# MLP weight staging with one load of the fourth block per quad, the squared scale moved to ScalarE, and an earlier probability copy in attention

A Trainium2 kernel in raw Bass, reviewed for correctness before it was run.

## The reference

~~~python
import math
import jax, jax.numpy as jnp
from jax import lax
import numpy as np
D_MODEL = 2048
BATCH = 1
SEQ = 512
DEPTH = 1
DEC_BATCH = 8
DEC_SEQ = 4
PAST_LEN = 4096
PAGE_SIZE = 128
N_MEM = 256
POOL_WIDTH = D_MODEL // 2
CONV_WIDTH = D_MODEL - POOL_WIDTH
POOL_WINDOWS = (2, 4, 8, 16)
N_POOL_GROUPS = len(POOL_WINDOWS)
POOL_GC = POOL_WIDTH // N_POOL_GROUPS
POOL_BUF = max(POOL_WINDOWS) - 1
CONV_K = 3
CONV_BUF = CONV_K - 1
N_CONV_HEADS = 8
IN_COLS = POOL_WIDTH + 3 * CONV_WIDTH
N_XHEADS = 4
XHEAD_DIM = D_MODEL // N_XHEADS
D_FF = 4 * D_MODEL
EPS = 1e-6
kernel_name = "hymba_pool_conv_memxattn_step"
def _rms(x, g):
    xf = x.astype(jnp.float32)
    y = xf * lax.rsqrt(jnp.mean(xf * xf, axis=-1, keepdims=True) + EPS)
    return (y * g.astype(jnp.float32)).astype(x.dtype)
def _pool_mixer(u_prev, u, pos0, w_pool, pool_scale):
    Bn, L, _ = u.shape
    ext = jnp.concatenate([u_prev, u], axis=1).astype(jnp.float32)
    cs = jnp.concatenate([jnp.zeros((Bn, 1, POOL_WIDTH), jnp.float32),
                          jnp.cumsum(ext, axis=1)], axis=1)
    end = cs[:, POOL_BUF + 1:POOL_BUF + 1 + L]
    pos = pos0 + jnp.arange(L)
    outs = []
    for g, w in enumerate(POOL_WINDOWS):
        sl = slice(g * POOL_GC, (g + 1) * POOL_GC)
        start = cs[:, POOL_BUF + 1 - w:POOL_BUF + 1 - w + L, sl]
        count = jnp.minimum(w, pos + 1).astype(jnp.float32)[None, :, None]
        mean = (end[..., sl] - start) / count
        d = (mean - u[..., sl].astype(jnp.float32)).astype(u.dtype)
        outs.append(jnp.einsum('blc,cd->bld', d, w_pool[g]))
    y = jnp.concatenate(outs, axis=-1) * pool_scale
    new_prev = jnp.concatenate([u_prev, u], axis=1)[:, -POOL_BUF:]
    return y, new_prev
def _conv_mixer(conv_prev, bg, cg, v, conv_w):
    L = v.shape[1]
    z = cg * v
    ext = jnp.concatenate([conv_prev, z], axis=1)
    c = conv_w[0] * ext[:, 0:L] + conv_w[1] * ext[:, 1:L + 1] + conv_w[2] * ext[:, 2:L + 2]
    return bg * c, ext[:, -CONV_BUF:]
def _mem_kv(mem, g_mem, w_k, w_v):
    m = _rms(mem, g_mem)
    Bn = mem.shape[0]
    k = (m @ w_k).reshape(Bn, N_MEM, N_XHEADS, XHEAD_DIM)
    v = (m @ w_v).reshape(Bn, N_MEM, N_XHEADS, XHEAD_DIM)
    return k, v
def _cross_attn(h, k, v, w_q, w_o):
    Bn, L, _ = h.shape
    q = (h @ w_q).reshape(Bn, L, N_XHEADS, XHEAD_DIM)
    s = jnp.einsum('blhd,bmhd->bhlm', q, k).astype(jnp.float32) / math.sqrt(XHEAD_DIM)
    p = jax.nn.softmax(s, axis=-1).astype(h.dtype)
    o = jnp.einsum('bhlm,bmhd->blhd', p, v).reshape(Bn, L, D_MODEL)
    return o @ w_o
def _layer(x, mem_k, mem_v, pool_prev, conv_prev, pos0,
           norm_mix, w_in, w_pool, pool_scale, conv_w, w_out,
           norm_attn, w_q, w_o, norm_mlp, w_up, w_down):
    h = _rms(x, norm_mix)
    proj = h @ w_in
    u = proj[..., :POOL_WIDTH]
    bg = proj[..., POOL_WIDTH:POOL_WIDTH + CONV_WIDTH]
    cg = proj[..., POOL_WIDTH + CONV_WIDTH:POOL_WIDTH + 2 * CONV_WIDTH]
    v = proj[..., POOL_WIDTH + 2 * CONV_WIDTH:]
    ya, new_pool = _pool_mixer(pool_prev, u, pos0, w_pool, pool_scale)
    yb, new_conv = _conv_mixer(conv_prev, bg, cg, v, conv_w)
    x = x + jnp.concatenate([ya, yb], axis=-1) @ w_out
    x = x + _cross_attn(_rms(x, norm_attn), mem_k, mem_v, w_q, w_o)
    hm = _rms(x, norm_mlp) @ w_up
    x = x + jnp.square(jax.nn.relu(hm)) @ w_down
    return x, new_pool, new_conv
def setup_inputs(seed: int = 0) -> dict:
    key = jax.random.key(seed)
    ks = jax.random.split(key, 24)
    f = jnp.float32
    n = lambda k, shape, s: jax.random.normal(k, shape, f) * s
    return {
        "x_prompt": n(ks[0], (BATCH, SEQ, D_MODEL), 1.0),
        "x_sample": n(ks[1], (DEC_BATCH, DEC_SEQ, D_MODEL), 1.0),
        "mem_prompt": n(ks[2], (BATCH, N_MEM, D_MODEL), 1.0),
        "cache_mem_k": n(ks[3], (DEPTH, DEC_BATCH, N_MEM, N_XHEADS, XHEAD_DIM), 1.0),
        "cache_mem_v": n(ks[4], (DEPTH, DEC_BATCH, N_MEM, N_XHEADS, XHEAD_DIM), 1.0),
        "state_pool": n(ks[5], (DEPTH, DEC_BATCH, POOL_BUF, POOL_WIDTH), 1.0),
        "state_conv": n(ks[6], (DEPTH, DEC_BATCH, CONV_BUF, CONV_WIDTH), 1.0),
        "norm_mix": 1.0 + n(ks[7], (DEPTH, D_MODEL), 0.05),
        "w_in": n(ks[8], (DEPTH, D_MODEL, IN_COLS), D_MODEL ** -0.5),
        "w_pool": n(ks[9], (DEPTH, N_POOL_GROUPS, POOL_GC, POOL_GC), POOL_GC ** -0.5),
        "pool_scale": 1.0 + n(ks[10], (DEPTH, POOL_WIDTH), 0.05),
        "conv_w": n(ks[11], (DEPTH, CONV_K, CONV_WIDTH), CONV_K ** -0.5),
        "w_out": n(ks[12], (DEPTH, D_MODEL, D_MODEL), D_MODEL ** -0.5),
        "norm_attn": 1.0 + n(ks[13], (DEPTH, D_MODEL), 0.05),
        "norm_mem": 1.0 + n(ks[14], (DEPTH, D_MODEL), 0.05),
        "w_q": n(ks[15], (DEPTH, D_MODEL, D_MODEL), D_MODEL ** -0.5),
        "w_k": n(ks[16], (DEPTH, D_MODEL, D_MODEL), D_MODEL ** -0.5),
        "w_v": n(ks[17], (DEPTH, D_MODEL, D_MODEL), D_MODEL ** -0.5),
        "w_o": n(ks[18], (DEPTH, D_MODEL, D_MODEL), D_MODEL ** -0.5),
        "norm_mlp": 1.0 + n(ks[19], (DEPTH, D_MODEL), 0.05),
        "w_up": n(ks[20], (DEPTH, D_MODEL, D_FF), D_MODEL ** -0.5),
        "w_down": n(ks[21], (DEPTH, D_FF, D_MODEL), D_FF ** -0.5),
        "norm_final": 1.0 + n(ks[22], (D_MODEL,), 0.05),
    }
def reference(x_prompt, x_sample, mem_prompt, cache_mem_k, cache_mem_v, state_pool, state_conv,
              norm_mix, w_in, w_pool, pool_scale, conv_w, w_out,
              norm_attn, norm_mem, w_q, w_k, w_v, w_o,
              norm_mlp, w_up, w_down, norm_final):
    xp, xs = x_prompt, x_sample
    pool_p, conv_p, memk_p, memv_p, pool_s, conv_s = [], [], [], [], [], []
    for l in range(DEPTH):
        lw = (norm_mix[l], w_in[l], w_pool[l], pool_scale[l], conv_w[l], w_out[l],
              norm_attn[l], w_q[l], w_o[l], norm_mlp[l], w_up[l], w_down[l])
        mk, mv = _mem_kv(mem_prompt, norm_mem[l], w_k[l], w_v[l])
        zp = jnp.zeros((xp.shape[0], POOL_BUF, POOL_WIDTH), xp.dtype)
        zc = jnp.zeros((xp.shape[0], CONV_BUF, CONV_WIDTH), xp.dtype)
        xp, npool, nconv = _layer(xp, mk, mv, zp, zc, 0, *lw)
        pool_p.append(npool); conv_p.append(nconv); memk_p.append(mk); memv_p.append(mv)
        xs, spool, sconv = _layer(xs, cache_mem_k[l], cache_mem_v[l], state_pool[l], state_conv[l],
                                  PAST_LEN, *lw)
        pool_s.append(spool); conv_s.append(sconv)
    y_prompt = _rms(xp, norm_final)
    y_sample = _rms(xs, norm_final)
    return (y_prompt, y_sample,
            jnp.stack(pool_p), jnp.stack(conv_p), jnp.stack(memk_p), jnp.stack(memv_p),
            jnp.stack(pool_s), jnp.stack(conv_s))
_drawn_inputs = setup_inputs
def setup_inputs(seed=0):
    import zlib
    import numpy as np
    out = dict(_drawn_inputs(seed))
    spreads = {}
    factors = {'norm_attn': 8.0}
    for name, (base, spread) in spreads.items():
        noise = np.random.default_rng([zlib.crc32(name.encode()), seed]).standard_normal(out[name].shape)
        drawn = base * np.exp(spread * noise) if base else spread * noise
        out[name] = __import__('jax').numpy.asarray(drawn.astype(out[name].dtype))
    for name, factor in factors.items():
        out[name] = (out[name] * factor).astype(out[name].dtype)
    return out
~~~

## The kernel before

This version passed the check below.

Parts that the change does not touch are left out, as marked.

~~~python
import concourse.bass as bass
from concourse import mybir
from contextlib import ExitStack, contextmanager
F32 = mybir.dt.float32
F32R = mybir.dt.float32r
ACT = mybir.ActivationFunctionType
ALU = mybir.AluOpType
AX = mybir.AxisListType
ds = bass.ds
P = 128
D = 2048
KT = D // P
SEQ, NB, DEC = 512, 8, 4
SAMPLE = NB * DEC
TOK = SEQ + SAMPLE
HALF = TOK // 2
CH = 8
MEM = 256
HEADS, HT = 4, 4
HD = HT * P
FF_CHUNKS = 8
WINDOWS = (16, 8, 4, 2)
PAD = 16
POOL_LINE = PAD + SEQ + NB * (PAD + DEC)
POOL_KEEP = 15
CPAD = 2
CONV_LINE = CPAD + SEQ + NB * (CPAD + DEC)
EPS = 1e-6
SCALE = float(HD) ** -0.5
RING = 4
UNIT = 1024
MEM_PIECES = ((0, 2), (2, 4), (4, 8), (8, 12), (12, 16))
G_MIX, G_ATTN, G_MEM, G_MLP, G_FINAL = (KT * n for n in range(5))
POOL_SCALE = 5 * KT
CONV_W = POOL_SCALE + CH
ONES = CONV_W + 3 * CH
IDENT = ONES + P
INV = IDENT + P
OWN = INV + PAD
PARAMS = OWN + 2 * SAMPLE
PHASES = [
# ... lines 42 to 60 left out
COUNTS = ("units", "tiles", "rounded", "values", "b", "a", "squares")
# ... lines 62 to 68 left out
START, TOTAL = starts()
UNITS = TOTAL["units"]
GROUPS = 4
SETS = 4
TURNS = 12
MLP = START["up_0"]["units"]
QUADS = 32
PRODUCTS = 7
SLOT_OF = (2, 3, 0, 1, 2, 3, 0)
FREED_BY = (3, 3, 3, 7, 4, 4, 4)
SOURCE_OF = (0, 1, 0, 4, 2, 1, 3)
SUM_OF = {2: 3, 3: 1, 4: 2, 5: 4}
STAGED_AT = (0, 1, 4, 5, 3, 2, 6)
HK = CH // 2
LAST = ((0, 0), (1, 0), (1, 1), (0, 1))
LAST_ORDER = (0, 1, 2, 4, 6, 3, 5)
ORDER = [p // 2 + CH * (p % 2) for p in range(KT)]
RELU_AT = (7, 4, 5, 6)
# ... lines 87 to 92 left out
class Steps:
# ... lines 94 to 103 left out
    @contextmanager
    def loop(self, first, last, each):
        before = self.base + self.n
        with self.eng.Fori(first, last) as i:
# ... lines 108 to 111 left out
def build(nc, weights, x_t, mem_t, params, cache_k, cache_v, pool_state, conv_state,
          y_t, k_t, v_out, pool_new, conv_new):
    ctx = ExitStack()
    with ctx:
# ... lines 116 to 123 left out
        A = at("inner_a", [P, KT, 2, TOK], F32R, a_at)
        B = at("inner_b", [P, CH, 2, TOK], F32R, b_at)
        MEMS = at("mem_split", [P, KT, 2, MEM], F32R, b_at)
        Q = at("queries", [P, KT, TOK], F32, b_at)
        a_half = a_at + CH * 2 * TOK * 4
        MEM_RAW = at("mem_raw", [P, KT, MEM], F32, a_half)
        x_at = room(KT * TOK * 4)
        X = at("residual", [P, KT, TOK], F32, x_at)
        RAW = at("unit_raw", [P, RING, UNIT], F32, room(RING * UNIT * 4))
        WHI = at("unit_high", [P, RING, UNIT], F32R, room(RING * UNIT * 4))
        WLO = at("unit_low", [P, RING, UNIT], F32R, room(RING * UNIT * 4))
        PAR = at("par", [P, PARAMS], F32, room(PARAMS * 4))
        RSTD_AT = room(TOK * 4)
        RSTD = at("rstd", [P, TOK], F32, RSTD_AT)
        SUMS = at("square_sums", [P, TOK], F32, room(TOK * 4))
        RSTDM = at("rstd_mem", [P, MEM + 2], F32, room((MEM + 2) * 4))
        t_at = room(5 * POOL_LINE * 4)
        TA, TB, TC, TD, TE = (at(f"temp_{n}", [P, POOL_LINE], F32, t_at + n * POOL_LINE * 4) for n in range(5))
        PSTATE = at("pool_state_in", [P, 2, NB * PAD], F32, room(2 * NB * PAD * 4))
        PNEW = at("pool_new_out", [P, 2, (NB + 1) * POOL_KEEP], F32, room(2 * (NB + 1) * POOL_KEEP * 4))
        CSTATE = at("conv_state_in", [P, CH, NB * CPAD], F32, room(CH * NB * CPAD * 4))
        cnew_at = room(CH * (NB + 1) * CPAD * 4)
        CNEW = at("conv_new_out", [P, CH, (NB + 1) * CPAD], F32, cnew_at)
        ROWMAX, NEGMAX, ROWSUM, ROWINV = (
            at(name, [P, 12], F32, room(48)) for name in ("row_max", "row_negmax", "row_sum", "row_inv"))
        assert place[0] <= nc.sbuf_usable_end, place[0]
        KV = at("kv_heads", [P, 2, UNIT], F32, a_half)
        CACHE_A = at("cache_ring_a", [P, 2, GROUPS, 512], F32, a_half + 8192)
        PTH = at("probs_turned_high", [P, 2, SEQ], F32R, a_half + 24576)
        PS = at("sample_probs_turned", [P, 2, 2, P], F32, a_half + 28672)
        OS = at("sample_out", [P, 2, HD], F32, a_half + 30720)
# ... lines 155 to 163 left out
        SUMW = at("unit_sum", [P, UNIT], F32, misc_at)
        UP_P1, UP_P6 = X[:, 0, 0:HALF], X[:, 1, 0:HALF]
        PARTIAL = at("partial", [P, 2, HALF], F32, x_at + 8 * TOK * 4)
        SCALE2 = X[:, 2:4, 0:HALF]
        XS = [X[:, 0:2, HALF:TOK], X[:, 2:4, HALF:TOK]]
        HM = at("hidden", [P, CH, HALF], F32, x_at + 4 * TOK * 4)
        SUM0 = at("unit_sum_first", [P, UNIT], F32, t_at + 2 * POOL_LINE * 4)
        STAGE = at("hidden_staged", [P, PRODUCTS, 2, HALF], F32R, x_at + 19584)
        STAGE_END = at("hidden_staged_last", [P, PRODUCTS, 2, HALF], F32R, slots_at[PRODUCTS - 1])
        SQ = at("squares_two", [P, 2, 2, TOK], F32, a_at)
        SQSUM = at("squares_sum", [P, 2, TOK], F32, a_at + 8704)
        RSTDF = at("rstd_final", [P, TOK], F32, a_at + 13056)
        FA, FB, FC = (at(f"final_{n}", [P, TOK], F32, a_at + 15232 + n * TOK * 4) for n in range(3))
        SCALE_E = at("scale_eps", [P, 2, HALF], F32, a_at + 30464)
        SQL = at("squares_last", [P, 4, 2, HALF], F32, a_at + 21760)
        x_kept = nc.dram_tensor("residual_kept", (KT, P, TOK), F32, kind="Internal").ap()
        scale_kept = nc.dram_tensor("scale_kept", (P, 2, HALF), F32, kind="Internal").ap()
        hidden7 = nc.dram_tensor("hidden_kept", (FF_CHUNKS, PRODUCTS, P, HK, 2, HALF), F32, kind="Internal").ap()
        CACHE_T = at("cache_ring_t", [P, 2, GROUPS, 512], F32, t_at)
        CACHE_LOW = at("cache_low_a", [P, SETS, GROUPS, 512], F32, a_at)
        CACHE_B = at("cache_low_b", [P, 2, GROUPS, 512], F32, b_at)
        PROBS = at("probs", [P, 12, MEM], F32, t_at)
        KEYS = at("keys_even", [P, UNIT], F32, t_at + 12288)
        PTL = at("probs_turned_low", [P, 2, SEQ], F32R, t_at + 12288)
        assert cnew_at - t_at >= 16384 and CH * 2 * TOK * 4 >= 34816
        M = ctx.enter_context(nc.psum_tensor("psum_main", [P, 4, 512], F32))
        S = ctx.enter_context(nc.psum_tensor("psum_side", [P, 4, 512], F32))
        def sem(name):
            return ctx.enter_context(nc.semaphore(name))
# ... lines 193 to 261 left out
        negmax_ready = sem("negmax_ready")
        exps = sem("exps")
        probs_ready = sem("probs_ready")
        turned = sem("turned")
        turned_out = sem("turned_out")
        turned_high = sem("turned_high")
        values_high = sem("values_high")
        values_split = sem("values_split")
        os_copied = sem("os_copied")
        pv_done = sem("pv_done")
        dve_steps = sem("dve_steps")
        block = ctx.enter_context(nc.Block())
        def stage(n):
            return STAGE if n < QUADS - 1 else STAGE_END
        def halves(ap):
            return ap.rearrange("p (a b) -> p a b", a=2)
        def pool_map_out(c):
            return (M, S)[c // 2 % 2][:, 2 * (c % 2):2 * (c % 2) + 2, 0:HALF]
        def turned_at(item):
            return item % 2
        def key_place(n):
            return (CACHE_T if n < 2 * SETS else CACHE_A)[:, n % 2]
        def value_place(g, m):
            if g == 0:
                return CACHE_LOW[:, m] if m < SETS else (CACHE_A if m < SETS + 2 else CACHE_B)[:, m % 2]
# ... lines 287 to 295 left out
        def _(sp):
            def load(turn, s):
                sp.dma_start(RAW[:, s, :], weights[turn * RING + s]).then_inc(raw_loaded[s], 16)
            mem_v = mem_t.rearrange("(k p) m -> p k m", p=P)
            load(0, 0)
# ... lines 301 to 310 left out
            for u in range(first // RING * RING, MLP):
                sp.wait_ge(split_ready, u + 1 - RING)
                source = u if u < first else first + ORDER[u - first]
                sp.dma_start(RAW[:, u % RING, :], weights[source]).then_inc(raw_loaded[u % RING], 16)
            def blocks(q):
                if q < QUADS:
# ... lines 317 to 323 left out
                return tuple(w[:, :, n:n + 512] for w in (first, second) for n in (0, 512))
            def into(q, tile):
                return tile if q < QUADS else tile.rearrange("p (u n) -> p u n", u=2)
            for q in range(2 * QUADS):
                w11, w12, w21, w22 = blocks(q)
                if q == 0:
                    sp.wait_ge(split_ready, MLP - 3)
                    sp.dma_start(into(q, RAW[:, 2, :]), w21).then_inc(mlp_raw[2], 16)
                    sp.wait_ge(psum_free, START["o_proj_1"]["tiles"] + 1)
                    sp.dma_start(into(q, SUM0[:, :]), w22).then_inc(mlp_raw[4], 16)
                    sp.wait_ge(split_ready, MLP - 1)
                    sp.dma_start(into(q, RAW[:, 0, :]), w11).then_inc(mlp_raw[0], 16)
                    sp.wait_ge(split_ready, MLP)
                    sp.dma_start(into(q, RAW[:, 1, :]), w12).then_inc(mlp_raw[1], 16)
                    sp.dma_start(into(q, RAW[:, 3, :]), w22).then_inc(mlp_raw[3], 16)
                else:
                    if q == 1:
                        sp.wait_ge(mlp_ready, 5)
                        sp.dma_start(into(q, RAW[:, 2, :]), w21).then_inc(mlp_raw[2], 16)
                    else:
                        sp.wait_ge(mlp_ready, PRODUCTS * (q - 1) + 4)
                        sp.dma_start(into(q, SUMW[:, :]), w22).then_inc(mlp_raw[4], 16)
                    if q > 1:
                        sp.wait_ge(mlp_ready, PRODUCTS * (q - 1) + 5)
                        sp.dma_start(into(q, RAW[:, 2, :]), w21).then_inc(mlp_raw[2], 16)
                    sp.wait_ge(mlp_sum, 4 * q)
                    sp.dma_start(into(q, RAW[:, 0, :]), w11).then_inc(mlp_raw[0], 16)
                    sp.wait_ge(mlp_ready, PRODUCTS * (q - 1) + 6)
                    sp.dma_start(into(q, RAW[:, 1, :]), w12).then_inc(mlp_raw[1], 16)
                    if q == 1:
                        sp.wait_ge(scale_ready, 1)
                        sp.wait_ge(sums_done, 4)
                        sp.dma_start(into(q, SUMW[:, :]), w22).then_inc(mlp_raw[4], 16)
                    sp.wait_ge(mlp_ready, PRODUCTS * q)
                    sp.dma_start(into(q, RAW[:, 3, :]), w22).then_inc(mlp_raw[3], 16)
            y_v = y_t.rearrange("h p t n -> p h t n")
            for h, pieces in ((0, ((0, 4, 1), (4, 8, 2), (8, 12, 3), (12, KT, 4))),
                              (1, ((0, 4, 5), (4, 8, 6), (8, 12, 7), (12, 14, 8), (14, KT, 9)))):
                for t0, t1, count_ready in pieces:
                    sp.wait_ge(y_ready, count_ready)
                    sp.dma_start(y_v[:, h, t0:t1, :], X[:, t0:t1, h * HALF:h * HALF + HALF]).then_inc(y_stored, 16)
            sp.wait_ge(y_stored, 16 * 9)
        @block.gpsimd
        def _(pool):
            x_v = x_t.rearrange("(k p) n -> p k n", p=P)
            pool.wait_ge(mem_loaded[len(MEM_PIECES) - 1], 16)
            def load_x(n):
# ... lines 371 to 474 left out
            for q in range(QUADS - 2):
# ... lines 476 to 480 left out
                if q == KT + 4:
                    pool.wait_ge(scale_ready, 4)
                    pool.dma_start(scale_kept, XS[0]).then_inc(scale_stored, 16)
                if q == KT + 6:
# ... lines 485 to 513 left out
        def _(act):
            def convert(u):
                turn, s = u
                act.wait_ge(raw_loaded[s], turn * 16 + 16)
                act.activation(WHI[:, s, :], RAW[:, s, :], ACT.Copy).then_inc(high_ready, 1)
            def convert_next(u):
                act.wait_ge(units_used, count(u))
                convert(later(u, RING))
            def root(n, source):
                act.wait_ge(var_ready, n + 1)
                act.activation(TD[:, 0:source.shape[1]], source, ACT.Abs_reciprocal_sqrt).then_inc(root_ready, 1)
            def square(k, n, source, width):
                act.wait_ge(summed, n - 1)
                act.activation((TA, TB)[k % 2][:, 0:width], source, ACT.Square).then_inc(squared, 1)
            def round_a(t, gain):
                act.activation(A[:, t, 0, :], X[:, t, :], ACT.Identity, scale=PAR[:, gain + t:gain + t + 1]) \
# ... lines 530 to 534 left out
            for n, (k0, k1) in enumerate(MEM_PIECES):
                act.wait_ge(mem_loaded[n], 16)
                for k in range(k0, k1):
                    act.activation(MEMS[:, k, 0, :], MEM_RAW[:, k, :], ACT.Identity,
                                   scale=PAR[:, G_MEM + k:G_MEM + k + 1]).then_inc(rounded, 1)
                if n in (2, 4):
                    convert((0, n // 2))
            for k in range(CH):
                if k >= 2:
                    act.wait_ge(summed, k - 1)
                act.activation((TA, TB)[k % 2][:, 0:2 * MEM].rearrange("p (a m) -> p a m", a=2),
                               MEM_RAW[:, 2 * k:2 * k + 2, :], ACT.Square).then_inc(squared, 1)
                if k == 1:
                    convert((0, 3))
# ... lines 549 to 570 left out
            for g in range(4):
# ... lines 572 to 575 left out
                for n in range(2):
                    c = 2 * g + n
                    act.activation(halves(B[:, c, 0, :]), pool_map_out(c), ACT.Identity,
                                   scale=PAR[:, POOL_SCALE + c:POOL_SCALE + c + 1]).then_inc(rounded, 1)
                if g % 2 == 1:
                    convert_next(unit("pool_map", 0, g // 2))
# ... lines 582 to 609 left out
            def attend(g, held):
                def split_values(j):
                    act.wait_ge(values_loaded[j], 16 * (g + 1))
                    act.wait_ge(units_used, START[f"o_proj_{g}"]["units"])
                    act.activation(WHI[:, j, :], KV[:, j, :], ACT.Copy).then_inc(values_high, 1)
                def high_turned(j, tt):
                    item = TURNS * g + (1, 7)[j] + tt
                    if (g or j) and tt == 0:
# ... lines 618 to 625 left out
                for j in range(2):
                    act.wait_ge(negmax_ready, 10 * g + j + 1)
                    for r in range(2):
                        e = 2 * j + r
                        act.activation(PROBS[:, e, :], S[:, 2 + j, r * MEM:r * MEM + MEM], ACT.Exp,
                                       bias=NEGMAX[:, e:e + 1], scale=SCALE,
                                       accum_out=ROWSUM[:, e:e + 1]).then_inc(exps, 1)
                for p in range(8):
                    act.wait_ge(negmax_ready, 10 * g + p + 3)
                    act.activation(PROBS[:, 4 + p, :], M[:, p % 4, 0:MEM], ACT.Exp, bias=NEGMAX[:, 4 + p:5 + p],
                                   scale=SCALE, accum_out=ROWSUM[:, 4 + p:5 + p]).then_inc(exps, 1)
                    if p == 5:
                        split_values(0)
                    if p == 6:
                        high_turned(0, 0)
                for tt in (1, 2, 3):
                    high_turned(0, tt)
                tiles = A if g == 0 else B
                def high_prompt(c):
                    act.wait_ge(pv_done, 8 * g + c + 1)
                    act.activation(tiles[:, c, 0, 0:SEQ], M[:, c % 4, 0:SEQ], ACT.Copy).then_inc(rounded, 1)
                def high_samples(j):
                    item = TURNS * g + (6, 11)[j]
                    act.wait_ge(turned, item + 1)
                    act.activation(tiles[:, HT * j:HT * j + HT, 0, SEQ:TOK],
                                   S[:, turned_at(item), 0:P].rearrange("p (c n) -> p c n", c=HT),
                                   ACT.Copy).then_inc(rounded, 1)
                high_prompt(0)
# ... lines 654 to 674 left out
            def high(q, i):
                taken = operand(q, i)
                slot, source = SLOT_OF[i], SOURCE_OF[taken]
                if taken in SUM_OF:
                    act.wait_ge(mlp_sum, 4 * q + SUM_OF[taken])
                else:
                    act.wait_ge(mlp_raw[source], 16 * (q + 1))
                before = PRODUCTS * q + i - FREED_BY[i]
                if before >= 0:
                    act.wait_ge(mlp_used, before + 1)
                else:
                    act.wait_ge(units_used, MLP - (2, 1, 4, 3)[slot] + 1)
                raw = RAW[:, source, :] if source < 4 else SUMW[:, :] if q else SUM0[:, :]
                act.activation(WHI[:, slot, :], raw, ACT.Copy).then_inc(mlp_high, 1)
            def high_tokens(i, k, source):
                act.activation(X7[i][:, k, 0, :], source, ACT.Copy).then_inc(tok_high[i], 1)
            def high_first(p):
                act.wait_ge(h_ready, p + 1)
                high_tokens(p % 2, p // 2, X[:, ORDER[p], 0:HALF])
            def high_mixed(k):
                for i, n in ((3, 1), (2, 3)):
                    act.wait_ge(tok_raw, 4 * k + n)
                    high_tokens(i, k, X7RAW[i][:, k, 1, :])
            def high_late(i, g):
                k, later_k = slice(4 * g, 4 * g + 4), slice(CH + 4 * g, CH + 4 * g + 4)
                act.wait_ge(units_used, MLP)
                if i == 6:
                    act.wait_ge(sums_done, 4)
                    act.wait_ge(mlp_ready, 4)
                act.wait_ge(tok_raw, 4 * (4 * g + 4))
                high_tokens(i, k, {4: X[:, k, HALF:TOK], 5: X[:, later_k, HALF:TOK], 6: X[:, later_k, 0:HALF]}[i])
            for p in range(KT):
# ... lines 707 to 719 left out
            def chain(q):
                return M[:, 2 * (q % 2), 0:HALF] if q < QUADS else M[:, 2 * (q % 2):2 * (q % 2) + 2, 0:HALF]
            def copy_out(q, i, out, source):
                act.wait_ge(mlp_used, PRODUCTS * q + i + 1)
                act.activation(out, source, ACT.Copy).then_inc(act_read, 1)
            def rectify(q, n, count_read, sign):
                act.wait_ge(dve_read, 3 * q + count_read)
                act.activation(HM[:, RELU_AT[n], :], HM[:, RELU_AT[n], :], ACT.Relu, scale=sign).then_inc(relu_done, 1)
            def gain(t, n0, n1):
                act.activation(X[:, t, n0:n1], X[:, t, n0:n1], ACT.Identity, scale=PAR[:, G_FINAL + t:G_FINAL + t + 1]) \
                    .then_inc(gained, 1)
            copy_out(0, 0, UP_P1, chain(0))
            high(0, 4)
            high_first(KT - 1)
            high_mixed(CH - 1)
            for g in range(2):
                high_late(4, g)
            copy_out(0, 2, UP_P6, chain(0))
            for g in range(2):
                high_late(5, g)
            rectify(0, 0, 1, 1.0)
            copy_out(0, 3, UP_P1, S[:, 2, 0:HALF])
            high(0, 5)
            for g in range(2):
                high_late(6, g)
            high(0, 6)
# ... lines 746 to 748 left out
            for q in range(1, 2 * QUADS + 1):
                n, ahead = q - 1, q < 2 * QUADS
                tail = q <= QUADS
                if tail:
                    act.wait_ge(mlp_used, PRODUCTS * q)
                    act.activation(HM[:, RELU_AT[1], :], chain(n), ACT.Relu, scale=-1.0).then_inc(act_read, 1)
                    rectify(n, 3, 3, 1.0)
                if ahead:
# ... lines 757 to 761 left out
                if tail:
# ... lines 763 to 766 left out
                    act.activation(HM[:, 0, :], HM[:, 7, :], ACT.Square)
                    act.activation(HM[:, 1:4, :], HM[:, 4:7, :], ACT.Square).then_inc(hid_ready, 1)
                if ahead:
                    high(q, 4)
# ... lines 771 to 774 left out
                if 0 <= g < 3:
                    for pair in range(2):
# ... lines 777 to 780 left out
                        act.activation(SQSUM[:, :, :] if t == 0 else SQ[:, pair, :, :], X[:, t:t + 2, :],
                                       ACT.Square).then_inc(sq_made, 1)
                        act.wait_ge(sq_made, 2 * g + pair + 1)
                        for tile in (t, t + 1):
# ... lines 785 to 803 left out
            def last_squares(piece):
                row, l = LAST[piece]
                act.wait_ge(last_read, (2, 7, 9, 10)[piece])
                act.activation(SQL[:, piece, :, :], X[:, 12 + 2 * row:14 + 2 * row, l * HALF:l * HALF + HALF],
                               ACT.Square).then_inc(sq_made, 1)
            def last_gain(piece):
                row, l = LAST[piece]
# ... lines 811 to 829 left out
        def _(dve):
# ... lines 831 to 838 left out
            def add_squares(k, n, out, width):
                dve.wait_ge(squared, n + 1)
                dve.wait_ge(summed, n)
                dve.tensor_tensor(out[:, 0:width], out[:, 0:width], (TA, TB)[k % 2][:, 0:width], ALU.add) \
                    .then_inc(summed, 1)
            def rstd(n, source, out, flat):
                dve.wait_ge(sums_done, n + 1)
                dve.tensor_scalar(out, source, 1.0 / D, EPS, ALU.mult, ALU.add).then_inc(var_ready, 1)
                width = flat.shape[1]
                y, z = TD[:, 0:width], TE[:, 0:width]
# ... lines 849 to 888 left out
            s0 = START["k_proj"]
            def key_tile(i, j, more=True, first=False):
                t = i * 4 + j
                if j >= 2 or not isinstance(i, int) or i:
# ... lines 893 to 931 left out
            for c in range(CH):
# ... lines 933 to 940 left out
                dve.tensor_tensor(own(TA)[:, :, PAD:PAD + DEC], by_row(ps[:, 1, SEQ - HALF:HALF]),
                                  by_row(RSTD[:, SEQ:TOK]), ALU.mult).then_inc(psum_free, 1)
                dve.wait_ge(pool_loaded[c % 2], 16 * (c // 2 + 1))
                steps.then(dve.tensor_copy(own(TA)[:, :, 0:PAD], by_row(PSTATE[:, c % 2, :])))
# ... lines 945 to 978 left out
            def add_to_residual(u, t, j):
                product(u)
                dve.tensor_tensor(halves(X[:, t, :]), M[:, 2 * (j % 2):2 * (j % 2) + 2, 0:HALF],
                                  halves(X[:, t, :]), ALU.add).then_inc(psum_free, 1)
            def down(name, extra=0):
                with dve.Fori(0, 4) as i:
# ... lines 985 to 1039 left out
            def query_tile(i, j, more=True):
# ... lines 1041 to 1043 left out
                dve.tensor_tensor(halves(Q[:, i * 2 + j, :]), M[:, 2 * j:2 * j + 2, 0:HALF],
                                  halves(RSTD[:, :]), ALU.mult).then_inc(psum_free, 1)
                if more:
                    convert_next(unit("q_proj", i, 2 * j + 1))
# ... lines 1048 to 1052 left out
            def attend(g, held):
# ... lines 1054 to 1074 left out
                def copy_turned_samples(j):
# ... lines 1076 to 1079 left out
                    dve.tensor_copy(PS[:, :, :, :].rearrange("p a r n -> p (a r n)"), S[:, turned_at(item), :]) \
                        .then_inc(turned_out, 1)
                def low_turned(j, tt):
                    item = TURNS * g + (1, 7)[j] + tt
                    dve.wait_ge(turned_high, 8 * g + HT * j + tt + 1)
                    dve.tensor_tensor(PTL[:, :, tt * P:tt * P + P],
                                      S[:, turned_at(item), 0:2 * P].rearrange("p (a b) -> p a b", a=2),
# ... lines 1087 to 1156 left out
                    add_to_residual(u, i * 4 + j, j)
                    convert_next(u)
            for j in range(4):
                u = unit("o_proj_0", 3, j)
                add_to_residual(u, 12 + j, j)
                if j < 2:
                    convert_next(u)
            attend(1, [unit("o_proj_0", 0, n) for n in (14, 15)])
            s1 = START["o_proj_1"]
            def low(q, i):
                slot, source = SLOT_OF[i], SOURCE_OF[operand(q, i)]
                dve.wait_ge(mlp_high, PRODUCTS * q + i + 1)
                raw = RAW[:, source, :] if source < 4 else SUMW[:, :] if q else SUM0[:, :]
                dve.tensor_tensor(WLO[:, slot, :], raw, WHI[:, slot, :].bitcast(F32), ALU.subtract) \
                    .then_inc(mlp_ready, 1)
            def sum_1(q):
                dve.wait_ge(mlp_raw[2], 16 * (q + 1))
                dve.wait_ge(mlp_raw[4], 16 * (q + 1))
                total = SUMW[:, :] if q else SUM0[:, :]
                dve.tensor_tensor(total, total, RAW[:, 2, :], ALU.add).then_inc(mlp_sum, 1)
            def sum_3(q):
                dve.wait_ge(mlp_raw[0], 16 * (q + 1))
                dve.wait_ge(mlp_sum, 4 * q + 1)
                dve.tensor_tensor(RAW[:, 2, :], RAW[:, 2, :], RAW[:, 0, :], ALU.add).then_inc(mlp_sum, 1)
            def sum_2(q):
                dve.wait_ge(mlp_sum, 4 * q + 2)
                dve.tensor_tensor(RAW[:, 0, :], RAW[:, 0, :], SUMW[:, :] if q else SUM0[:, :], ALU.add).then_inc(mlp_sum, 1)
            def sum_4(q):
                dve.wait_ge(mlp_sum, 4 * q + 3)
                dve.tensor_tensor(RAW[:, 1, :], RAW[:, 1, :], RAW[:, 0, :], ALU.add).then_inc(mlp_sum, 1)
            def normalise_tile(p):
                t = ORDER[p]
                dve.wait_ge(x_spilled[p % 2], 16 * (p // 2 + 1))
                dve.scalar_tensor_tensor(X[:, t, :], X[:, t, :], PAR[:, G_MLP + t:G_MLP + t + 1], RSTD[:, :],
                                         ALU.mult, ALU.mult).then_inc(h_ready, 1)
            def b_block(j, l, k):
                return X[:, CH * j + k, l * HALF:l * HALF + HALF]
            def low_tokens(i, k, n, source=None):
                dve.wait_ge(tok_high[i], n)
                dve.tensor_tensor(X7[i][:, k, 1, :], X7RAW[i][:, k, 1, :] if source is None else source,
                                  X7[i][:, k, 0, :].bitcast(F32), ALU.subtract).then_inc(tok_ready[i], 1)
            def mix_tokens(k):
                t1, t2 = X7RAW[3][:, k, 1, :], X7RAW[2][:, k, 1, :]
                dve.wait_ge(h_ready, 2 * k + 2)
                dve.tensor_tensor(t1, b_block(0, 0, k), b_block(0, 1, k), ALU.subtract).then_inc(tok_raw, 1)
                dve.tensor_tensor(b_block(0, 1, k), b_block(1, 1, k), b_block(0, 1, k), ALU.subtract) \
                    .then_inc(tok_raw, 1)
                dve.wait_ge(tok_raw, 4 * k + 2)
                dve.scalar_tensor_tensor(t2, b_block(0, 1, k), -1.0, b_block(0, 0, k), ALU.mult, ALU.subtract) \
                    .then_inc(tok_raw, 1)
                dve.wait_ge(tok_raw, 4 * k + 3)
                dve.wait_ge(tok_ready[1], k + 1)
                dve.scalar_tensor_tensor(b_block(1, 0, k), t2, -1.0, b_block(1, 0, k), ALU.mult, ALU.subtract) \
                    .then_inc(tok_raw, 1)
            def low_mixed(k):
                low_tokens(3, k, k + 1)
                low_tokens(2, k, k + 1)
            def low_late(i, g):
                k, later_k = slice(4 * g, 4 * g + 4), slice(CH + 4 * g, CH + 4 * g + 4)
                low_tokens(i, k, g + 1, {4: X[:, k, HALF:TOK], 5: X[:, later_k, HALF:TOK],
                                         6: X[:, later_k, 0:HALF]}[i])
            def scale_begin():
                dve.scalar_tensor_tensor(SCALE2, halves(RSTD[:, :]), 1.0 / D, halves(RSTD[:, :]),
                                         ALU.mult, ALU.mult).then_inc(scale_ready, 1)
            for p in range(KT - 1):
                u = unit("o_proj_1", 0, p)
                add_to_residual(u, ORDER[p], p)
                if p < KT - RING:
                    convert_next(u)
                if p >= KT - 3:
                    low(0, p - (KT - 3))
                if p < KT - 2:
                    add_squares(p, p + s1["squares"], SUMS, TOK)
                if p:
                    normalise_tile(p - 1)
                if p == KT - 2:
# ... lines 1233 to 1239 left out
                    low_tokens(0, p // 2, p // 2 + 1, b_block(0, 0, p // 2))
                if p == KT - 4:
                    sum_1(0)
                if p == KT - 3:
                    sum_3(0)
            normalise_tile(KT - 2)
            add_to_residual(unit("o_proj_1", 0, KT - 1), ORDER[KT - 1], KT - 1)
            low_mixed(CH - 2)
            low_tokens(0, CH - 1, CH, b_block(0, 0, CH - 1))
            low(0, 2)
            low(0, 3)
            normalise_tile(KT - 1)
            scale_begin()
            low_tokens(1, CH - 1, CH, b_block(1, 0, CH - 1))
            mix_tokens(CH - 1)
            low_mixed(CH - 1)
            low(0, 4)
            for g in range(2):
                low_late(4, g)
            def scale_squared():
                dve.wait_ge(sums_done, 4)
                dve.wait_ge(scale_ready, 1)
                for h in range(2):
                    dve.scalar_tensor_tensor(SCALE2[:, h, :], S[:, 1 + 2 * h, 0:HALF], D * EPS, SCALE2[:, h, :],
                                             ALU.add, ALU.mult).then_inc(scale_ready, 1)
            def scale_residual(t):
                dve.wait_ge(xs_loaded[t % 2], 16 * (t // 2 + 1))
                dve.wait_ge(scale_ready, 3)
                dve.tensor_tensor(XS[t % 2], XS[t % 2], SCALE2, ALU.mult).then_inc(xs_scaled, 1)
            def scale_eps():
                dve.wait_ge(xs_stored[0], 16 * KT // 2)
                dve.scalar_tensor_tensor(XS[0], SCALE2, EPS, SCALE2, ALU.mult, ALU.mult).then_inc(scale_ready, 1)
            def chain(q):
                return M[:, 2 * (q % 2), 0:HALF] if q < QUADS else M[:, 2 * (q % 2):2 * (q % 2) + 2, 0:HALF]
            def read_up(q, i, n, bank, partial, count_act, sign):
                dve.wait_ge(mlp_used, PRODUCTS * q + i + 1)
                dve.wait_ge(act_read, 4 * q + count_act)
                if q:
                    dve.wait_ge(hid_ready, q)
                    if n >= 2:
                        dve.wait_ge(stage_ready, 2 * q)
                dve.tensor_tensor(HM[:, RELU_AT[n], :], bank, partial, ALU.add).then_inc(dve_read, 1)
            def mix_hidden(n):
                dve.wait_ge(hid_ready, n + 1)
# ... lines 1284 to 1307 left out
            def add_pair(g, pair):
                dve.wait_ge(sq_made, 2 * g + pair + 1)
                if 2 * g + pair > 1:
                    dve.wait_ge(sq_added, 2 * g + pair - 1)
                dve.tensor_tensor(SQSUM[:, :, :], SQSUM[:, :, :], SQ[:, pair, :, :], ALU.add).then_inc(sq_added, 1)
            def last_add(count, producer, made, tiles, l, bank, op):
                dve.wait_ge(producer, made)
# ... lines 1315 to 1318 left out
            def last_added(piece, count):
# ... lines 1320 to 1322 left out
                dve.tensor_tensor(SQSUM[:, :, l:l + HALF], SQSUM[:, :, l:l + HALF], SQL[:, piece, :, :],
                                  ALU.add).then_inc(sq_added, 1)
            b2, b3 = S[:, 0:2, 0:HALF], S[:, 2:4, 0:HALF]
            last_chain = chain(2 * QUADS - 1)
# ... lines 1327 to 1426 left out
            def variance(n, h):
                dve.wait_ge(sums_done, 5 + n)
                dve.scalar_tensor_tensor(RSTDF[:, last_half(h)], S[:, h, 0:HALF], 1.0 / D, SCALE_E[:, h, :],
                                         ALU.mult, ALU.add).then_inc(var_ready, 1)
            def newton(n, h):
                half = last_half(h)
# ... lines 1433 to 1461 left out
        def _(pe):
            ones, ident = PAR[:, ONES:ONES + P], PAR[:, IDENT:IDENT + P]
            def split_products(outs, weights_at, inner, first, last):
                passes = [(WHI, 0), (WHI, 1), (WLO, 0)]
                for n, (w, part) in enumerate(passes):
# ... lines 1467 to 1469 left out
                return ins
            def multiply(u, m, tiles, k0, first, last, ready=None):
                pe.wait_ge(split_ready, count(u))
                outs = [M[:, 2 * m + h, 0:HALF] for h in range(2)]
# ... lines 1474 to 1482 left out
            def up_tile(name, extra, n, t, ready=None, between=None):
# ... lines 1484 to 1488 left out
                multiply(unit(name, extra, n + 1), m, A, CH, False, True, ready)
            def up(name, tiles, extra=0, t0=None, first=0):
                t0 = START[name]["tiles"] if t0 is None else t0
                with pe.Fori(first, tiles // 2) as i:
                    for j in range(2):
                        up_tile(name, i + extra, 2 * j, i * 2 + j + t0)
            def down(name, tiles, ready, extra=0, t0=None, apart=False):
# ... lines 1496 to 1504 left out
                with pe.Fori(1 if apart else 0, 4) as i:
                    group(i, range(4))
            def sum_squares(n, squares, halves=(0, 1)):
                pe.wait_ge(summed, squares)
                for h in halves:
# ... lines 1510 to 1622 left out
            def attend(g):
# ... lines 1624 to 1643 left out
                def turn_sample_probs(j):
# ... lines 1645 to 1650 left out
                    ins.then_inc(turned, 1)
                def turn_probs(j, tt):
                    e = 4 + 4 * j + tt
                    pe.wait_ge(probs_ready, 12 * g + e + 1)
# ... lines 1655 to 1748 left out
            def product(q, i, out, start):
                slot = SLOT_OF[i]
                pe.wait_ge(mlp_ready, PRODUCTS * q + i + 1)
                for m in range(1 if q < QUADS else 2):
                    bank = out if q < QUADS else out[:, m, :]
# ... lines 1754 to 1826 left out
            def last_product(p, out, start, read=(), parts=False):
                q, slot = 2 * QUADS - 1, SLOT_OF[p]
                pe.wait_ge(mlp_ready, PRODUCTS * q + p + 1)
                moving = B7[(FF_CHUNKS - 1) % 2][LAST_ORDER[p]]
                for m in range(2):
# ... lines 1832 to 1917 left out
def kernel(**inputs):
# ... lines 1919 to 1923 left out
    args = [nc.dram_tensor(name, a.shape, F32, kind="ExternalInput").ap() for name, a in arrays.items()]
    outs = {"y_t": (2, P, KT, HALF), "k_t": (KT, P, MEM), "v_out": (4, 2, P, 512),
            "pool_new": (CH, P, (NB + 1) * POOL_KEEP), "conv_new": (P, CH, (NB + 1) * CPAD)}
    args += [nc.dram_tensor(name, shape, F32, kind="ExternalOutput").ap() for name, shape in outs.items()]
# ... lines 1928 to 1939 left out
~~~

## The change

Each MLP quad used to load its w22 block twice, once as a product operand and once as the base of a sum. From quad 1 on, the new version loads it once and lets `SUMW` and `RAW[:, 3, :]` trade roles by the parity of q, so the sum is written into the buffer that does not hold w22. The first step of the residual scale moves from VectorE to ScalarE as a `Square` with scale D^-0.5. In attention, the second turned-probability copy is issued before the last exponential to shorten the wait on TensorE.

~~~diff
--- before.py
+++ after.py
@@ -270,8 +270,12 @@
         os_copied = sem("os_copied")
         pv_done = sem("pv_done")
         dve_steps = sem("dve_steps")
         block = ctx.enter_context(nc.Block())
+        def place_22(q):
+            return SUMW[:, :] if q % 2 else RAW[:, 3, :]
+        def place_1(q):
+            return RAW[:, 3, :] if q % 2 else SUMW[:, :] if q else SUM0[:, :]
         def stage(n):
             return STAGE if n < QUADS - 1 else STAGE_END
         def halves(ap):
             return ap.rearrange("p (a b) -> p a b", a=2)
@@ -341,9 +345,9 @@
                         sp.wait_ge(mlp_ready, 5)
                         sp.dma_start(into(q, RAW[:, 2, :]), w21).then_inc(mlp_raw[2], 16)
                     else:
                         sp.wait_ge(mlp_ready, PRODUCTS * (q - 1) + 4)
-                        sp.dma_start(into(q, SUMW[:, :]), w22).then_inc(mlp_raw[4], 16)
+                        sp.dma_start(into(q, place_22(q)), w22).then_inc(mlp_raw[3], 16)
                     if q > 1:
                         sp.wait_ge(mlp_ready, PRODUCTS * (q - 1) + 5)
                         sp.dma_start(into(q, RAW[:, 2, :]), w21).then_inc(mlp_raw[2], 16)
                     sp.wait_ge(mlp_sum, 4 * q)
@@ -352,11 +356,9 @@
                     sp.dma_start(into(q, RAW[:, 1, :]), w12).then_inc(mlp_raw[1], 16)
                     if q == 1:
                         sp.wait_ge(scale_ready, 1)
                         sp.wait_ge(sums_done, 4)
-                        sp.dma_start(into(q, SUMW[:, :]), w22).then_inc(mlp_raw[4], 16)
-                    sp.wait_ge(mlp_ready, PRODUCTS * q)
-                    sp.dma_start(into(q, RAW[:, 3, :]), w22).then_inc(mlp_raw[3], 16)
+                        sp.dma_start(into(q, place_22(q)), w22).then_inc(mlp_raw[3], 16)
             y_v = y_t.rearrange("h p t n -> p h t n")
             for h, pieces in ((0, ((0, 4, 1), (4, 8, 2), (8, 12, 3), (12, KT, 4))),
                               (1, ((0, 4, 5), (4, 8, 6), (8, 12, 7), (12, 14, 8), (14, KT, 9)))):
                 for t0, t1, count_ready in pieces:
@@ -637,9 +639,10 @@
                     if p == 5:
                         split_values(0)
                     if p == 6:
                         high_turned(0, 0)
-                for tt in (1, 2, 3):
+                        high_turned(0, 1)
+                for tt in (2, 3):
                     high_turned(0, tt)
                 tiles = A if g == 0 else B
                 def high_prompt(c):
                     act.wait_ge(pv_done, 8 * g + c + 1)
@@ -683,9 +686,9 @@
                 if before >= 0:
                     act.wait_ge(mlp_used, before + 1)
                 else:
                     act.wait_ge(units_used, MLP - (2, 1, 4, 3)[slot] + 1)
-                raw = RAW[:, source, :] if source < 4 else SUMW[:, :] if q else SUM0[:, :]
+                raw = RAW[:, source, :] if source < 3 else place_22(q) if source == 3 else place_1(q)
                 act.activation(WHI[:, slot, :], raw, ACT.Copy).then_inc(mlp_high, 1)
             def high_tokens(i, k, source):
                 act.activation(X7[i][:, k, 0, :], source, ACT.Copy).then_inc(tok_high[i], 1)
             def high_first(p):
@@ -729,8 +732,10 @@
                 act.activation(X[:, t, n0:n1], X[:, t, n0:n1], ACT.Identity, scale=PAR[:, G_FINAL + t:G_FINAL + t + 1]) \
                     .then_inc(gained, 1)
             copy_out(0, 0, UP_P1, chain(0))
             high(0, 4)
+            act.wait_ge(tok_raw, 4 * 4)
+            act.activation(SCALE2, halves(RSTD[:, :]), ACT.Square, scale=float(D) ** -0.5).then_inc(scale_ready, 1)
             high_first(KT - 1)
             high_mixed(CH - 1)
             for g in range(2):
                 high_late(4, g)
@@ -1165,23 +1170,27 @@
             s1 = START["o_proj_1"]
             def low(q, i):
                 slot, source = SLOT_OF[i], SOURCE_OF[operand(q, i)]
                 dve.wait_ge(mlp_high, PRODUCTS * q + i + 1)
-                raw = RAW[:, source, :] if source < 4 else SUMW[:, :] if q else SUM0[:, :]
+                raw = RAW[:, source, :] if source < 3 else place_22(q) if source == 3 else place_1(q)
                 dve.tensor_tensor(WLO[:, slot, :], raw, WHI[:, slot, :].bitcast(F32), ALU.subtract) \
                     .then_inc(mlp_ready, 1)
             def sum_1(q):
                 dve.wait_ge(mlp_raw[2], 16 * (q + 1))
-                dve.wait_ge(mlp_raw[4], 16 * (q + 1))
-                total = SUMW[:, :] if q else SUM0[:, :]
-                dve.tensor_tensor(total, total, RAW[:, 2, :], ALU.add).then_inc(mlp_sum, 1)
+                if q == 0:
+                    dve.wait_ge(mlp_raw[4], 16)
+                    first = SUM0[:, :]
+                else:
+                    dve.wait_ge(mlp_raw[3], 16 * (q + 1))
+                    first = place_22(q)
+                dve.tensor_tensor(place_1(q), first, RAW[:, 2, :], ALU.add).then_inc(mlp_sum, 1)
             def sum_3(q):
                 dve.wait_ge(mlp_raw[0], 16 * (q + 1))
                 dve.wait_ge(mlp_sum, 4 * q + 1)
                 dve.tensor_tensor(RAW[:, 2, :], RAW[:, 2, :], RAW[:, 0, :], ALU.add).then_inc(mlp_sum, 1)
             def sum_2(q):
                 dve.wait_ge(mlp_sum, 4 * q + 2)
-                dve.tensor_tensor(RAW[:, 0, :], RAW[:, 0, :], SUMW[:, :] if q else SUM0[:, :], ALU.add).then_inc(mlp_sum, 1)
+                dve.tensor_tensor(RAW[:, 0, :], RAW[:, 0, :], place_1(q), ALU.add).then_inc(mlp_sum, 1)
             def sum_4(q):
                 dve.wait_ge(mlp_sum, 4 * q + 3)
                 dve.tensor_tensor(RAW[:, 1, :], RAW[:, 1, :], RAW[:, 0, :], ALU.add).then_inc(mlp_sum, 1)
             def normalise_tile(p):
@@ -1214,11 +1223,8 @@
             def low_late(i, g):
                 k, later_k = slice(4 * g, 4 * g + 4), slice(CH + 4 * g, CH + 4 * g + 4)
                 low_tokens(i, k, g + 1, {4: X[:, k, HALF:TOK], 5: X[:, later_k, HALF:TOK],
                                          6: X[:, later_k, 0:HALF]}[i])
-            def scale_begin():
-                dve.scalar_tensor_tensor(SCALE2, halves(RSTD[:, :]), 1.0 / D, halves(RSTD[:, :]),
-                                         ALU.mult, ALU.mult).then_inc(scale_ready, 1)
             for p in range(KT - 1):
                 u = unit("o_proj_1", 0, p)
                 add_to_residual(u, ORDER[p], p)
                 if p < KT - RING:
@@ -1248,9 +1254,8 @@
             low_tokens(0, CH - 1, CH, b_block(0, 0, CH - 1))
             low(0, 2)
             low(0, 3)
             normalise_tile(KT - 1)
-            scale_begin()
             low_tokens(1, CH - 1, CH, b_block(1, 0, CH - 1))
             mix_tokens(CH - 1)
             low_mixed(CH - 1)
             low(0, 4)
~~~

## The check

The check is the build for the chip, then a run in the instruction-level simulator with its race detector on. The run must end, and the outputs must be finite and agree with the reference within bounds. The ways it can end:

A. it passes
B. a data race: two accesses to the same memory (SBUF, PSUM or DRAM) that nothing orders, a PSUM bank conflict among them
C. a semaphore race: a wait that different increments can meet, or an increment or clear that is not ordered with a wait and can change what the wait sees
D. deadlock or hang: instructions wait on each other for ever, whether the build finds the cycle, the simulator stops, or the run times out
E. NaN or inf turns up in an output or on the way
F. wrong values: finite, but they differ from the reference by more than the check allows
G. a read of memory that was never written or still holds another tile's data, or an access out of bounds
H. the build refuses the kernel: no space, an operand or instruction that the hardware rules do not allow, or a check of the builder such as low-precision accumulation
I. the chip stops the program with an error

## The review, before the run

**Buffer rotation.** For q ≥ 2, `place_22(q)` is the same buffer as `place_1(q-1)`. Its old contents are read by `sum_2(q-1)`, `high(q-1,3)` and `low(q-1,3)`. SP waits `mlp_ready >= PRODUCTS*(q-1)+4`, which is `low(q-1,3)`. `sum_2` precedes that through `mlp_sum` 4(q-1)+3, `high(q-1,2)` and `low(q-1,2)`. Safe.

In the other direction, `sum_1(q)` writes `place_1(q)`, which for q = 1 and q ≥ 2 is `place_22(q-1)`. That buffer is read by `high(q-1,6)` and `low(q-1,6)`. `sum_1` has no wait for them, so at the least VectorE program order must put it after `low(q-1,6)`. That loop is not shown. For q=1, w22 is issued only after `mlp_ready` 6, so a place after `low(0,6)` is natural. Some risk of B remains.

q=0 is unchanged: `SUM0` through `mlp_raw[4]`, `RAW[:,3]` through `mlp_raw[3]`. For the last quad, operand 3 moves to position 5, but no load follows it.

**Semaphore `mlp_raw[3]`.** This place deserves the least trust. Loads 0 and 1 now both add 16 to it, into different buffers. Load 0 goes to `RAW[:,3]`, and its only waiter is `high(0,6)` at 16, because `sum_1(0)` waits on `mlp_raw[4]`.

Before, the second increment came after `sp.wait_ge(mlp_ready, PRODUCTS * q)`, which is 7 for q=1. That means `low(0,6)`, hence `high(0,6)`, hence the wait at 16 had passed. That line is deleted.

What remains before load 1 is:
- `mlp_ready` 5 and 6, where `low(0,5)` needs only `high(0,5)`;
- `mlp_sum` 4, which does not depend on `mlp_raw[3]`;
- `scale_ready` 1, now signalled by ScalarE right after `high(0,4)`;
- `sums_done` 4, which `high_late(6, g)` awaits before `high(0,6)`.

None of these implies that `mlp_raw[3] >= 16` was seen. The wait at 16 can therefore be met by parts of load 0 and load 1 together. The Trainium skill's DMA page warns of exactly this: two DMAs in flight on one semaphore can satisfy the earlier count before the first has landed, and one queue does not order their completion. In practice load 0 is probably long finished, but no line orders it.

For q ≥ 2, `sum_1(q-1)` observes 16·q before load q is issued, so the prefix is fixed. Even there, load q's increment is concurrent with the wait of `high(q-1,6)` at 16·q. Elsewhere the kernel keeps one semaphore per slot (`raw_loaded[s]`, `x_spilled[p % 2]`), which suggests the detector cares.

**SCALE2 on ScalarE.** The target `X[:, 2:4, 0:HALF]` was read by `low_tokens(0, 2..3)` and `mix_tokens(2..3)`. `act.wait_ge(tok_raw, 4 * 4)` is the fourth operation of k=3. By the visible tail's pattern, `low_tokens(0,3)` precedes it on VectorE. ScalarE's own reads come earlier in its program, and `low_tokens(0, 2..3)` waited for them through `tok_high`.

RSTD was written long before. The load over `SUMW`, which appears to overlap RSTD, is still held back from `normalise_tile(15)`: `mlp_ready` 5 is `low(0,4)`, which comes later on VectorE. `scale_squared` waits for `scale_ready` 1 before adding, so the count has one order. (RSTD·D^-0.5)² equals RSTD²/D up to rounding. Shapes are [P,2,272] on both sides.

**Attention.** `high_turned(0,1)` is item 12g+2, which reuses S bank 0. It needs `probs_ready` 12g+6 and the VectorE copy of item 0. It would deadlock if VectorE placed that copy or that probability behind the last exponential. Exponentials up to p=6 are already done by then, so a cycle looks unlikely, though the code is hidden.

**Other points.** `sum_1` becomes an out-of-place add with the same operands, so values agree. Every place is written before it is read. Dtypes and APs are ordinary.

Chances: A 0.31, B 0.10, C 0.47, D 0.07, E 0.01, F 0.02, G 0.01, H 0.01, I 0.00.

Forecast: C.

## The result

The version failed with a semaphore race.

~~~text
SemaphoreRace: SP (I-239) increments semaphore 154:mlp_raw_3 from 16 to 32 and is not ordered after Activation (I-2323)'s wait for it >= 16, which can be met by SP (I-230) (incremented it to 16) and also by this update: on hardware the wait may pass after either.
~~~

## The repair

A later version passed the same check. Against the failing version:

~~~diff
--- before.py
+++ after.py
@@ -265,18 +265,20 @@
         turned = sem("turned")
         turned_out = sem("turned_out")
         turned_high = sem("turned_high")
         values_high = sem("values_high")
         values_split = sem("values_split")
         os_copied = sem("os_copied")
         pv_done = sem("pv_done")
         dve_steps = sem("dve_steps")
         block = ctx.enter_context(nc.Block())
+        def landed_22(q):
+            return (mlp_raw[4], 16 * (q // 2 + 2)) if q % 2 else (mlp_raw[3], 16 * (q // 2 + 1))
         def place_22(q):
             return SUMW[:, :] if q % 2 else RAW[:, 3, :]
         def place_1(q):
             return RAW[:, 3, :] if q % 2 else SUMW[:, :] if q else SUM0[:, :]
         def stage(n):
             return STAGE if n < QUADS - 1 else STAGE_END
         def halves(ap):
             return ap.rearrange("p (a b) -> p a b", a=2)
         def pool_map_out(c):
@@ -340,30 +342,30 @@
                     sp.wait_ge(split_ready, MLP)
                     sp.dma_start(into(q, RAW[:, 1, :]), w12).then_inc(mlp_raw[1], 16)
                     sp.dma_start(into(q, RAW[:, 3, :]), w22).then_inc(mlp_raw[3], 16)
                 else:
                     if q == 1:
                         sp.wait_ge(mlp_ready, 5)
                         sp.dma_start(into(q, RAW[:, 2, :]), w21).then_inc(mlp_raw[2], 16)
                     else:
                         sp.wait_ge(mlp_ready, PRODUCTS * (q - 1) + 4)
-                        sp.dma_start(into(q, place_22(q)), w22).then_inc(mlp_raw[3], 16)
+                        sp.dma_start(into(q, place_22(q)), w22).then_inc(mlp_raw[3 + q % 2], 16)
                     if q > 1:
                         sp.wait_ge(mlp_ready, PRODUCTS * (q - 1) + 5)
                         sp.dma_start(into(q, RAW[:, 2, :]), w21).then_inc(mlp_raw[2], 16)
                     sp.wait_ge(mlp_sum, 4 * q)
                     sp.dma_start(into(q, RAW[:, 0, :]), w11).then_inc(mlp_raw[0], 16)
                     sp.wait_ge(mlp_ready, PRODUCTS * (q - 1) + 6)
                     sp.dma_start(into(q, RAW[:, 1, :]), w12).then_inc(mlp_raw[1], 16)
                     if q == 1:
                         sp.wait_ge(scale_ready, 1)
                         sp.wait_ge(sums_done, 4)
-                        sp.dma_start(into(q, place_22(q)), w22).then_inc(mlp_raw[3], 16)
+                        sp.dma_start(into(q, place_22(q)), w22).then_inc(mlp_raw[3 + q % 2], 16)
             y_v = y_t.rearrange("h p t n -> p h t n")
             for h, pieces in ((0, ((0, 4, 1), (4, 8, 2), (8, 12, 3), (12, KT, 4))),
                               (1, ((0, 4, 5), (4, 8, 6), (8, 12, 7), (12, 14, 8), (14, KT, 9)))):
                 for t0, t1, count_ready in pieces:
                     sp.wait_ge(y_ready, count_ready)
                     sp.dma_start(y_v[:, h, t0:t1, :], X[:, t0:t1, h * HALF:h * HALF + HALF]).then_inc(y_stored, 16)
             sp.wait_ge(y_stored, 16 * 9)
         @block.gpsimd
         def _(pool):
@@ -674,18 +676,20 @@
             for n in (12, 13):
                 convert_next(unit("o_proj_0", 0, n))
             attend(1, [unit("o_proj_0", 0, n) for n in (14, 15)])
             s1 = START["o_proj_1"]
             def high(q, i):
                 taken = operand(q, i)
                 slot, source = SLOT_OF[i], SOURCE_OF[taken]
                 if taken in SUM_OF:
                     act.wait_ge(mlp_sum, 4 * q + SUM_OF[taken])
+                elif source == 3:
+                    act.wait_ge(*landed_22(q))
                 else:
                     act.wait_ge(mlp_raw[source], 16 * (q + 1))
                 before = PRODUCTS * q + i - FREED_BY[i]
                 if before >= 0:
                     act.wait_ge(mlp_used, before + 1)
                 else:
                     act.wait_ge(units_used, MLP - (2, 1, 4, 3)[slot] + 1)
                 raw = RAW[:, source, :] if source < 3 else place_22(q) if source == 3 else place_1(q)
                 act.activation(WHI[:, slot, :], raw, ACT.Copy).then_inc(mlp_high, 1)
@@ -1174,19 +1178,20 @@
                 raw = RAW[:, source, :] if source < 3 else place_22(q) if source == 3 else place_1(q)
                 dve.tensor_tensor(WLO[:, slot, :], raw, WHI[:, slot, :].bitcast(F32), ALU.subtract) \
                     .then_inc(mlp_ready, 1)
             def sum_1(q):
                 dve.wait_ge(mlp_raw[2], 16 * (q + 1))
                 if q == 0:
                     dve.wait_ge(mlp_raw[4], 16)
                     first = SUM0[:, :]
                 else:
-                    dve.wait_ge(mlp_raw[3], 16 * (q + 1))
+                    dve.wait_ge(*landed_22(q))
+                    dve.wait_ge(mlp_ready, PRODUCTS * q)
                     first = place_22(q)
                 dve.tensor_tensor(place_1(q), first, RAW[:, 2, :], ALU.add).then_inc(mlp_sum, 1)
             def sum_3(q):
                 dve.wait_ge(mlp_raw[0], 16 * (q + 1))
                 dve.wait_ge(mlp_sum, 4 * q + 1)
                 dve.tensor_tensor(RAW[:, 2, :], RAW[:, 2, :], RAW[:, 0, :], ALU.add).then_inc(mlp_sum, 1)
             def sum_2(q):
                 dve.wait_ge(mlp_sum, 4 * q + 2)
                 dve.tensor_tensor(RAW[:, 0, :], RAW[:, 0, :], place_1(q), ALU.add).then_inc(mlp_sum, 1)
~~~

## Which parts matter

Each of these was run through the same check:

- only the part of the repair at lines 360 to 360 (from `sp.dma_start(into(q, place_22(q)), w22).then_inc(mlp_raw[3], 16)`) of the failing version: deadlocked ("DeadlockException: Deadlock detected! / simulate(): machine quiescent with 7 timeline(s) still parked — deadlock: /   core 0 I-15773: parked on SemWait { wait: SyncWait { sync_type: semaphore, id: 160, ant_name: Some("act_read"), wait_mode: sem_ge_imm, wait_value: Some(5), wait_reg: None }, receive_overhead_ns: 12 }")
- the repair without its part at lines 349 to 349 (from `sp.dma_start(into(q, place_22(q)), w22).then_inc(mlp_raw[3], 16)`) of the failing version: deadlocked ("DeadlockException: Deadlock detected! / simulate(): machine quiescent with 8 timeline(s) still parked — deadlock: /   core 0 I-16122: parked on SemWait { wait: SyncWait { sync_type: semaphore, id: 161, ant_name: Some("dve_read"), wait_mode: sem_ge_imm, wait_value: Some(8), wait_reg: None }, receive_overhead_ns: 12 }")
- the repair without its part at lines 683 to 683 (from `else:`) of the failing version: deadlocked ("DeadlockException: Deadlock detected! / simulate(): machine quiescent with 7 timeline(s) still parked — deadlock: /   core 0 I-16122: parked on SemWait { wait: SyncWait { sync_type: semaphore, id: 161, ant_name: Some("dve_read"), wait_mode: sem_ge_imm, wait_value: Some(8), wait_reg: None }, receive_overhead_ns: 12 }")
- the repair without its part at lines 1183 to 1183 (from `dve.wait_ge(mlp_raw[3], 16 * (q + 1))`) of the failing version: deadlocked ("DeadlockException: Deadlock detected! / simulate(): machine quiescent with 7 timeline(s) still parked — deadlock: /   core 0 I-15773: parked on SemWait { wait: SyncWait { sync_type: semaphore, id: 160, ant_name: Some("act_read"), wait_mode: sem_ge_imm, wait_value: Some(5), wait_reg: None }, receive_overhead_ns: 12 }")
- only the part of the repair at lines 274 to 274 (from `def place_22(q):`) of the failing version: failed with a semaphore race, as before
- only the part of the repair at lines 349 to 349 (from `sp.dma_start(into(q, place_22(q)), w22).then_inc(mlp_raw[3], 16)`) of the failing version: failed with a semaphore race, as before

## Why

**The fault.** In the failing version the second w22 load of quad 0 (load 0; the first fills `SUM0` on `mlp_raw[4]`) and the w22 load of quad 1 (load 1) both increment `mlp_raw[3]`, although they fill different buffers:
- Load 0 goes to `RAW[:, 3, :]` and takes the semaphore to 16.
- Load 1 goes to `place_22(1)`, which is `SUMW`, and takes it to 32.

The only wait for 16 on it is in `high`, for operand 6 of quad 0. `sum_1(0)` uses `mlp_raw[4]`.

**The instructions.** If each SP wait and load takes one number, the trip q=1 has four waits and loads up to `RAW[:, 0, :]`, two more for `RAW[:, 1, :]`, the `scale_ready` and `sums_done` waits, then load 1. That is nine after load 0, which matches I-230 and I-239.

**The missing order.** Before the change, `sp.wait_ge(mlp_ready, PRODUCTS * q)` stood ahead of the second increment. Seven counts of `mlp_ready` imply `low(0,6)`, hence `high(0,6)`, hence the finished wait. The change deleted it.

The waits left are `mlp_ready` 5 and 6, `mlp_sum` 4, `scale_ready` 1 and `sums_done` 4. ScalarE runs `high(0,5)`, then the `high_late(6, g)` calls, then `high(0,6)`. So `mlp_ready` can reach 6 while the wait for 16 has not yet been issued. Load 1 may then raise the count, as the message says.

**Later quads.** By reading, only part of the pattern recurs: `sum_1(q-1)` has already seen 16·q before load q is issued. Load q waits only for `PRODUCTS * (q - 1) + 4`, while operand 6 of quad q-1 still has to wait for 16·q.

**What cures it.** The repair gives `RAW[:, 3, :]` and `SUMW` separate counts. Even loads use `mlp_raw[3]`, odd loads `mlp_raw[4]`, and `landed_22` supplies the values: 16, 32, 48 on `[3]`, and 32, 48 on `[4]` after the 16 from the `SUM0` load.
- Load 2 is the next increment of `[3]`. It follows `mlp_ready` 11, that is `low(1,3)` and `high(1,3)`, which come after `high(0,6)` on ScalarE.
- Load 1 on `[4]` follows `mlp_sum` 4, hence `sum_1(0)`'s wait for 16.

This is a real order, not a silenced check.

**What the runs of parts show.**
- The definition alone, or the q ≥ 2 load line alone, leaves the race.
- The q=1 line alone ends the reported race but deadlocks. On VectorE `sum_1(1)` waits for `mlp_raw[3]` 32. On SP only load 2 can supply that, and it stands behind the wait for `mlp_ready` 11. Reaching 11 needs `high(1,3)`, which waits for `mlp_sum` 5 from `sum_1(1)`.
- The repair without its `sum_1` part meets the same cycle and prints the same parked wait.
- Without the q ≥ 2 load line, `mlp_raw[4]` stays at 32 while `sum_1(3)` waits for 48.
- Without the `high` part, operand 6 of quad 2 waits on ScalarE for `mlp_raw[3]` 48. That comes from load 4 on SP, behind `mlp_ready` 25, which needs the later `high(3,3)`.

The load lines and the waits must therefore change together. The printed parked waits on `act_read` and `dve_read` are downstream; the other timelines are not shown.

**Not settled.** `dve.wait_ge(mlp_ready, PRODUCTS * q)` in `sum_1` was never removed alone. By reading, the cure of the race does not need it, since the `mlp_ready` wait before load q+2 already places that load after both waits on load q. It guards the rewrite of `place_1(q)`, which `low(q-1,6)` reads. Because the repair runs to the end, `low(q-1,6)` stands before `sum_1(q)` on VectorE. Whether the check would accept program order alone there is not run.

The ScalarE square and the earlier probability copy stay as they were in the repaired version, and have nothing to do with the fault.

## On a chip

Yes in principle, at quad 0: the Trainium skill's DMA page states that two DMAs in flight on one semaphore can satisfy the earlier count before the first has landed, so ScalarE could copy stale words of `RAW[:, 3, :]` into `WHI`. By the code, load 0 has several loads and waits in which to land first, so it should be rare; no rate was measured. In later quads `sum_1` has already seen the full count for that block, so there the data would be safe.

## The review in hindsight

The review named the cause and the letter. The deciding step was to treat the deleted `sp.wait_ge(mlp_ready, PRODUCTS * q)` as an ordering edge, and then to list every wait left before load 1 and ask of each whether it implies that the wait for 16 had passed. Setting `high(0,5)`, `high_late(6, g)` and `high(0,6)` in ScalarE order showed that `mlp_ready` 6 does not.

It also separated quad 0, where the data itself is exposed, from later quads, where `sum_1(q-1)` has already seen the count but the wait in `high` is still concurrent. The repair changes both load lines, because `landed_22` counts the odd loads on `mlp_raw[4]`.

Two remarks were weaker than the rest. The remark that one semaphore per slot elsewhere "suggests the detector cares" is an inference from style, and the argument did not need it. The doubt about `sum_1(q)` overwriting a buffer before `low(q-1,6)` had read it rested on a loop left out above. The repaired run has `dve.wait_ge(mlp_ready, PRODUCTS * q)` in `sum_1`, so it shows only that `low(q-1,6)` stands first on VectorE, not that program order alone would be accepted.

## What to carry to other kernels

When a change merges two loads or rotates a buffer, list every increment of the semaphore and every wait on it, and, where a wait can be met by one load and also by a later one, check that the later one is issued only after a wait for the earlier load's count has passed. A deleted wait may have been the only line that ordered this, even when it looks like buffer protection only. If two loads into different buffers can be in flight together, give each buffer its own semaphore, and change the increments and all the waits together: the partial versions here deadlocked or kept the race.
